# A change to a kernel

A Trainium2 kernel in raw Bass. Each change is traced through the code before it is run; then its result is given, and at the end why.

## The inputs

From the reference program:

~~~python
D_MODEL = 1024
BATCH = 1
SEQ = 1024
DEPTH = 1
DEC_BATCH = 8
DEC_SEQ = 4
PAST_LEN = 1024
PAGE_SIZE = 128
NSA_HEADS = 8
NSA_GROUPS = 2
NSA_HPG = NSA_HEADS // NSA_GROUPS
HEAD_DIM = 64
CMP_STRIDE = 16
CMP_LEN = 2 * CMP_STRIDE
CMP_HID = HEAD_DIM
SLC_BLOCK = 64
N_SEL = 16
WINDOW = 512
Q_BLOCK = 128
GLA_HEADS = 4
GLA_DK = 64
GLA_DV = 128
GLA_GATE_RANK = 16
GLA_TAU = 16.0
GLA_CHUNK = 64
D_FF = -(-8 * D_MODEL // (3 * 256)) * 256
EPS = 1e-6
NSA_Q = NSA_HEADS * HEAD_DIM
NSA_KV = 2 * NSA_GROUPS * HEAD_DIM
NSA_GATE = 3 * NSA_HEADS
GLA_QK = GLA_HEADS * GLA_DK
GLA_V = GLA_HEADS * GLA_DV
SPLIT_SIZES = (NSA_Q, NSA_KV, NSA_KV, NSA_KV, NSA_GATE, GLA_QK, GLA_QK, GLA_V, GLA_GATE_RANK, GLA_V, 2 * D_MODEL)
SPLIT_POINTS = tuple(int(s) for s in np.cumsum(SPLIT_SIZES)[:-1])
D_IN = sum(SPLIT_SIZES)
kernel_name = 'hybrid_nsa_gla_adaln_decoder_step'
~~~

The reference program's inputs, by name, type and shape:

~~~text
x_prompt: float32 [1, 1024, 1024]
x_sample: float32 [8, 4, 1024]
cache_cmp_kv: float32 [1, 80, 128, 2, 2, 64]
cache_slc_kv: float32 [1, 80, 128, 2, 2, 64]
state_win_kv: float32 [1, 8, 512, 2, 2, 64]
state_gla: float32 [1, 8, 4, 64, 128]
page_table: int32 [8, 8]
c_prompt: float32 [1, 1024]
c_sample: float32 [8, 1024]
w_ada: float32 [1, 1024, 6144]
b_ada: float32 [1, 6144]
g_pre_mix: float32 [1, 1024]
g_post_mix: float32 [1, 1024]
w_in: float32 [1, 1024, 4904]
cmp_w1_k: float32 [1, 2048, 64]
cmp_b1_k: float32 [1, 64]
cmp_w2_k: float32 [1, 64, 64]
cmp_pe_k: float32 [1, 32, 64]
cmp_w1_v: float32 [1, 2048, 64]
cmp_b1_v: float32 [1, 64]
cmp_w2_v: float32 [1, 64, 64]
cmp_pe_v: float32 [1, 32, 64]
w_gla_a2: float32 [1, 16, 256]
b_gla_a: float32 [1, 256]
gla_norm_g: float32 [1, 128]
w_nsa_o: float32 [1, 512, 1024]
w_gla_o: float32 [1, 512, 1024]
w_out: float32 [1, 1024, 1024]
g_pre_ffn: float32 [1, 1024]
g_post_ffn: float32 [1, 1024]
w_ff_gate: float32 [1, 1024, 2816]
w_ff_up: float32 [1, 1024, 2816]
w_ff_down: float32 [1, 2816, 1024]
~~~

## The kernel

This version passes the check below. Parts that the changes do not touch are left out, as marked.

~~~python
from contextlib import ExitStack
import numpy as np
import concourse.bacc as bacc
import concourse.bass as bass
from concourse import mybir
from concourse.bass_utils import run_bass_kernel_spmd
F32 = mybir.dt.float32
I32 = mybir.dt.int32
ALU = mybir.AluOpType
ACT = mybir.ActivationFunctionType
X = mybir.AxisListType.X
P = 128
D = 1024
KD = D // P
SEQ = 1024
QT = SEQ // P
NB = 8
DS = 4
ST = NB * DS
T = SEQ + ST
TT = QT + 1
NW = T // 3
# ... lines 23 to 30 left out
GDK = 64
GDV = 128
GH = 4
RANK = 16
CH = 64
# ... lines 36 to 38 left out
EPS = 1e-6
# ... lines 40 to 57 left out
Z_Q, Z_KC, Z_KS, Z_KW, Z_QG, Z_KG, Z_VC, Z_VS, Z_VW, Z_VG, ZU = 0, 4, 5, 6, 7, 9, 11, 12, 13, 14, 18
# ... lines 59 to 61 left out
HALF = T // 2
# ... lines 63 to 76 left out
def allocate(nc, ctx):
# ... lines 78 to 81 left out
    def sem(name):
        return nc.alloc_semaphore(name)
    m.sb, m.sem = sb, sem
    m.ps = ctx.enter_context(nc.psum_tensor("ps", [P, 8, 512], F32))
# ... lines 86 to 89 left out
    at = [sum(sizes[:i]) for i in range(6)]
    m.big = sb("big", [P, at[5]])
    m.zT = m.big[:, 0:at[1]].rearrange("p (u t) -> p u t", t=T)
    m.oglaT = m.big[:, at[1]:at[2]].rearrange("p (h t) -> p h t", t=T)
    m.vg = m.big[:, at[2]:at[3]].rearrange("p (i h v) -> p i h v", i=TT, h=GH)
# ... lines 95 to 107 left out
    m.ident = sb("ident", [P, P])
    m.acc = sb("acc", [P, T])
# ... lines 110 to 123 left out
    m.tail = z[:, Z_TAIL * T:ZU * T]
# ... lines 125 to 131 left out
    m.B = [ogf[:, p * T:(p + 1) * T] for p in range(2)]
# ... lines 133 to 155 left out
        ins = pe.matmul(out, w[:, k, :], rhs(k), start=first and k == 0, stop=last and k == nk - 1)
# ... lines 157 to 167 left out
def ada_product(pe, m, pair, bank=7):
    for k in range(KD):
        q = 32 * (k % 4)
        ins = pe.matmul(m.ps[q:q + 32, bank, 0:2 * P], m.cT[:, k, :], m.ring[:, 2 * pair:2 * pair + 2, k, :],
                        start=k < 4, stop=k >= KD - 4)
    return ins
def ada_turn(pe, m, bank=7, rows=None):
    rows = m.ada_rows if rows is None else rows
    for c in range(2):
        ins = pe.matmul(m.ps[:, bank, 256 + c * NCOND:256 + (c + 1) * NCOND], rows[:, c * P:(c + 1) * P], m.fold[:, :],
                        start=True, stop=True)
    return ins
def ada_keep(act, m, unit, bank=7):
    return act.activation(m.modT[:, bass.ds(unit, 2), :],
                          m.ps[:, bank, 256:256 + 2 * NCOND].rearrange("p (u c) -> p u c", c=NCOND), ACT.Copy)
def ada_rows(act, m, bank=7, rows=None):
# ... lines 184 to 205 left out
    act.activation(u, u, ACT.Tanh, scale=0.7978845608028654).then_inc(g_act, 1)
# ... lines 207 to 215 left out
def stage_prepare(m, I, O):
    nc, ps = m.nc, m.ps
# ... lines 218 to 222 left out
    ss, ms, rec, rstd = (m.work[:, 3432 + 16 * i:3432 + 16 * i + TT] for i in range(4))
# ... lines 224 to 242 left out
    NP = NB // 2
# ... lines 244 to 257 left out
    with nc.Block() as block:
# ... lines 259 to 379 left out
        def _(act):
# ... lines 381 to 395 left out
            def square(i, n):
                act.wait_ge(sq_done, i)
                act.activation(junk[0:n, :].unsqueeze(1), xs[0:n, bass.ds(i, 1), :], ACT.Square,
                               accum_out=ss[0:n, bass.ds(i, 1)]).then_inc(sq_done, 1)
# ... lines 400 to 521 left out
def stage_project(m, I, O):
    nc, ps = m.nc, m.ps
# ... lines 524 to 586 left out
    with nc.Block() as block:
# ... lines 588 to 610 left out
        def _(pool):
            pool.dma_start(O["win_s"][0].rearrange("b t a g d -> b t (a g d)")[:, 0:WIN - DS],
                           I["state_win_kv"][0].rearrange("b t a g d -> b t (a g d)")[:, DS:WIN]).then_inc(
# ... lines 614 to 626 left out
            for u in range(PAIRS):
# ... lines 628 to 635 left out
                pool.tensor_tensor(q.s2, q.s1, q.a11, ALU.subtract).then_inc(left, 1)
                pool.tensor_tensor(q.s3, q.a11, q.a21, ALU.subtract).then_inc(left, 1)
# ... lines 638 to 640 left out
                pool.tensor_tensor(q.s4, q.a12, q.s2, ALU.subtract).then_inc(left, 1)
# ... lines 642 to 737 left out
        def _(act):
# ... lines 739 to 749 left out
            for u in range(PAIRS):
                b = 2 * bank(u, "P1")
                act.wait_ge(made, 7 * u + 1)
                act.activation(quarter(u, 1, 0), ps[:, b:b + 2, 0:NH], ACT.Copy).then_inc(copied, 1)
            for i in range(TT):
# ... lines 755 to 758 left out
                act.activation(kst[0:n, i % NS], ps[0:n, 3 * (i % 2)].rearrange("p (c n) -> p c n", c=4),
                               ACT.Copy).then_inc(rows_act, 1)
        @block.vector
        def _(dve):
            dve.wait_ge(ones_set, 1)
            dve.tensor_tensor(t1, b12, b11, ALU.subtract).then_inc(right, 1)
            dve.wait_ge(right, 1)
            dve.tensor_tensor(t2, b22, t1, ALU.subtract).then_inc(right, 1)
# ... lines 767 to 775 left out
            dve.tensor_tensor(t3, b22, b12, ALU.subtract).then_inc(right, 1)
            dve.wait_ge(soft_step, 6)
            dve.scalar_tensor_tensor(out=lg[:, 0:2048], in0=lg[:, 0:2048], scalar=0.0, in1=soft[:, 0:2048], op0=ALU.min,
                                     op1=ALU.subtract).then_inc(lg_ok, 1)
            dve.scalar_tensor_tensor(out=lg[0:ST, 2048:2304], in0=lg[0:ST, 2048:2304], scalar=0.0,
                                     in1=soft[0:ST, 2048:2304], op0=ALU.min, op1=ALU.subtract).then_inc(lg_ok, 1)
            dve.wait_ge(lg_ok, 2)
            dve.wait_ge(right, 2)
            dve.tensor_tensor(t4, b21, t2, ALU.subtract).then_inc(right, 1)
# ... lines 785 to 788 left out
            for u in range(PAIRS):
# ... lines 790 to 800 left out
                if u < 2:
                    b = 2 * bank(u, "cum")
                    dve.wait_ge(cum_mm, u + 1)
                    dve.tensor_copy(m.B[u][:, 0:SEQ], ps[:, b:b + 2, :].rearrange("p a b -> p (a b)")).then_inc(b_ok, 1)
                if u == 2:
                    dve.wait_ge(cum_mm, 3)
                    for q in range(2):
                        ins = dve.tensor_copy(m.B[q][:, SEQ:T], ps[:, 2 * bank(u, "cum"), q * ST:(q + 1) * ST])
                    ins.then_inc(b_ok, 1)
            for i in range(TT):
# ... lines 811 to 818 left out
                dve.tensor_copy(m.vg[0:n, i], ps[0:n, b + 2, :].rearrange("p (c n) -> p c n", c=4)).then_inc(
# ... lines 820 to 822 left out
    ins = pool.affine_select(out=ap, in_=ap, compare_op=ALU.is_ge, fill=0.0, base=base, pattern=pattern,
                             channel_multiplier=mult)
    return ins
def recurrence_masks(pool, m, cst):
    M12, mS, bm = m.mask_pair, m.mask_new, m.batch_mask
# ... lines 828 to 830 left out
    for ins in (pool.memset(M12, 0.0), pool.memset(mS, 1.0), pool.memset(bm, 1.0)):
        ins.then_inc(cst, 1)
        n += 1
    pool.wait_ge(cst, n)
    pool.memset(m1, 1.0).then_inc(cst, 1)
    pool.memset(m2[:, :, 1, :], 1.0).then_inc(cst, 1)
    n += 2
    pool.wait_ge(cst, n)
    first = [(m1.rearrange("p (c t) -> p c t", c=4), [[32, 4], [1, 32]], 0, -1),
             (m2[:, :, 1, :], [[-64, 2], [0, 32]], 0, 1),
             (mS.rearrange("p (c t) -> p c t", c=8), [[4, 8], [1, 4]], 0, -1),
             (bm, [[-4, 8]], 0, 1)]
    second = [(m1.rearrange("p (c t) -> p c t", c=4), [[-32, 4], [0, 32]], 0, 1),
              (m2[:, :, 1, :], [[64, 2], [0, 32]], 31, -1),
              (mS.rearrange("p (c t) -> p c t", c=8), [[-4, 8], [0, 4]], 0, 1),
              (bm, [[4, 8]], 3, -1)]
    for group in (first, second):
        for ap, pattern, base, mult in group:
            keep(pool, cst, ap, pattern, base, mult).then_inc(cst, 1)
            n += 1
        pool.wait_ge(cst, n)
def stage_gla(m, I, O):
    nc, ps = m.nc, m.ps
# ... lines 854 to 886 stand in the diff
    w1k = first_layer_in_ring(m)
    ada_used, ada_row, ada_kept = (m.sem("middle_modulation_used"), m.sem("middle_modulation_rows"),
# ... lines 889 to 896 stand in the diff
            def units(*pairs):
                for j in pairs:
                    sp.wait_ge(ada_used, j - 1)
# ... lines 900 to 909 stand in the diff
            for x, name in enumerate(("slc_s", "win_s")):
# ... lines 911 to 949 stand in the diff
        @block.tensor
        def _(pe):
            pairs = iter(range(NM))
            def ada(n):
                for _ in range(n):
                    j = next(pairs)
                    if j:
                        pe.wait_ge(ada_row, j)
                        ada_turn(pe, m, MB, m.mid_rows)
# ... lines 959 to 983 stand in the diff
                pe.wait_ge(s_done, 32 * p + 32)
                def scores(i):
                    tok = slice(i * P, (i + 1) * P)
                    for c, (a, b) in enumerate(((Kd, Qd), (Ko, Qo))):
                        for hh in range(2):
                            r = slice(64 * hh, 64 * hh + 64)
# ... lines 990 to 992 left out
                def sums(i):
                    for hh in range(2):
                        for a in range(2):
                            pe.matmul(ps[:, 4 + 2 * (i % 2) + hh, 0:P], am[:, i % 2, (2 * hh + a) * P:(2 * hh + a + 1) * P],
                                      m.vg[:, i, 2 * p + hh, :], start=a == 0, stop=False)
                    for c in range(2):
                        for hh in range(2):
                            r = slice(64 * hh, 64 * hh + 64)
                            bank = 4 + 2 * (i % 2) + hh
# ... lines 1002 to 1025 stand in the diff
                ins.then_inc(smp_own, 1)
                pe.wait_ge(smp_own, p + 1)
                for b in range(NB):
# ... lines 1029 to 1043 stand in the diff
                if i >= 4:
                    pe.wait_ge(ow, i - 3)
                for h in range(GH):
                    ins = pe.transpose(ps[:, i % 4, h * P:h * P + n], m.vg[0:n, i, h, :], m.ident[0:n, 0:n])
                ins.then_inc(oT, 1)
# ... lines 1049 to 1054 stand in the diff
                    act.wait_ge(ada_used, j + 1)
# ... lines 1056 to 1102 stand in the diff
                act.activation(m.oglaT[:, :, i * P:i * P + n], ps[:, i % 4, :].rearrange("p (h t) -> p h t", h=GH)[:, :, 0:n],
                               ACT.Copy, scale=m.vecT[:, V_GNORM:V_GNORM + 1]).then_inc(ow, 1)
        @block.vector
        def _(dve):
            steps = [0]
            def chain(ins):
                steps[0] += 1
                ins.then_inc(own, 1)
                dve.wait_ge(own, steps[0])
            def blocks(a, n, lo=0, hi=SEQ):
                return a[:, lo:hi].rearrange("p (c t) -> p c t", t=n)
# ... lines 1114 to 1162 stand in the diff
                    if i >= 2:
                        dve.wait_ge(o_mm, QT * p + i - 1)
                    dve.scalar_tensor_tensor(out=am[:, i % 2].rearrange("p (h x) -> p h x", h=2),
# ... lines 1166 to 1214 stand in the diff
    kt = [m.work[:, 1024 * i:1024 * (i + 1)].rearrange("p (t n) -> p t n", t=CS) for i in range(2)]
    x, u, h = ([m.work[:, 2048 + 128 * i + 64 * kv:2048 + 128 * i + 64 * kv + 63] for kv in range(2)] for i in range(3))
    w_set, w_ok = m.sem("prompt_block_diagonal_zeroed"), m.sem("prompt_value_weights_in")
    kt_done, cmp_mm = m.sem("prompt_tokens_laid_out"), m.sem("prompt_compress_sums")
    g_act, g_dve, out_mm = m.sem("prompt_gelu_by_act"), m.sem("prompt_gelu_by_dve"), m.sem("prompt_compressed_products")
    with nc.Block() as block:
# ... lines 1221 to 1253 left out
        def _(act):
            act.activation(kt[1].rearrange("p t n -> p n t"),
                           m.zT[:, Z_VC, 0:SEQ].rearrange("p (n t) -> p n t", t=CS), ACT.Copy).then_inc(kt_done, 1)
# ... lines 1257 to 1259 left out
        def _(dve):
            dve.wait_ge(kt_done, 1)
            dve.tensor_copy(kt[0].rearrange("p t n -> p n t"),
                            m.zT[:, Z_KC, 0:SEQ].rearrange("p (n t) -> p n t", t=CS)).then_inc(kt_done, 1)
# ... lines 1264 to 1270 left out
def stage_samples(m, I, O):
    nc, ps = m.nc, m.ps
    W, tail = m.work, m.tail
    RB = 2 * HP * DS
    BQ = P // RB
    NQ = NB // BQ
    kv = m.past
    kv_in = [m.past_in, [m.sem(f"past_of_quad1_in_buffer{b}") for b in range(BQ)]]
    assert NQ == 2
    gateB = m.vgf[:, 4096:4480].rearrange("p (k h t) -> p k h t", k=3, h=HP)
    kw = [m.zT[:, Z_KC, 512 * i:512 * (i + 1)].rearrange("p (j c) -> p j c", c=GD) for i in range(2)]
    KT = [tail[:, 1024 * i:1024 + 1024 * i] for i in range(2)]
    S = tail[:, 2048:3104]
    PT = tail[:, 3104:4256].rearrange("p (j r) -> p j r", r=P)
# ... lines 1285 to 1301 left out
    NJ = NSLC - 2
# ... lines 1303 to 1309 left out
    pT, pt_act, pt_dve, pv, on_ok, oT, gated = (m.sem("probabilities_turned"), m.sem("turned_by_act"),
# ... lines 1311 to 1325 left out
    with nc.Block() as block:
# ... lines 1327 to 1366 left out
        def _(pe):
            pairs = iter(range(NA))
            def ada(n):
                for _ in range(n):
                    j = next(pairs)
                    if j:
                        pe.wait_ge(rows_ok, j)
                        ada_turn(pe, m)
                    for c in range(2):
                        if j < 2:
                            pe.wait_ge(ada_first[2 * j + c], 16)
                        else:
                            pe.wait_ge(ada_in[2 * (j % 2) + c], 16 * (j // 2))
                    ada_product(pe, m, j % 2).then_inc(ada_used, 2)
# ... lines 1381 to 1388 left out
            def turn_keys(q, br, b):
                n = kn(q, br, b)
                if br == 1:
                    pe.wait_ge(kv_in[q][b], 16 * NPAGE)
                else:
                    pe.wait_ge(k_in[b % 2], 16 * (2 * q + b // 2 + 1))
                for j in range(KJ[br]):
                    ins = pe.transpose(ps[:, 3 + 2 * (n % 2) + j // 4, (j % 4) * P:(j % 4 + 1) * P],
                                       kv[b][:, j, 0:GD] if br == 1 else kw[b % 2][:, j, :], m.ident[:, :])
                ins.then_inc(kT, 1)
            for r, (q, br) in enumerate(seq):
# ... lines 1400 to 1455 left out
                pe.transpose(ps[:, 2, 2 * P:3 * P], on, m.ident[:, :]).then_inc(oT, 1)
# ... lines 1457 to 1459 left out
        def _(act):
            pairs = iter(range(NA))
            def ada(n):
                for _ in range(n):
                    j = next(pairs)
                    act.wait_ge(ada_used, 2 * j + 2)
                    if j:
                        ada_keep(act, m, FIRST_LATE + 2 * j - 2)
                    ada_rows(act, m).then_inc(rows_ok, 1)
            for r, (q, br) in enumerate(seq):
# ... lines 1470 to 1480 left out
                act.activation(S[:, 0:L], ps[:, 0, 0:63] if br == 0 else S[:, 0:L], ACT.Exp, bias=nmx,
                               accum_out=den).then_inc(ex, 1)
# ... lines 1483 to 1495 left out
            def chain(ins):
                steps[0] += 1
                ins.then_inc(c_own, 1)
                dve.wait_ge(c_own, steps[0])
# ... lines 1500 to 1589 left out
    for ap, pattern, base, mult in ((past[:, 1024 - P:1024], [[-1, P]], 0, 1), (win[:, 0:P], [[1, P]], -1, -1),
                                    (win[:, 4 * P:5 * P], [[-1, P]], 0, 1), (cm, [[P, QT], [-CS, 64]], 1 - CL, 1)):
        pool.affine_select(out=ap, in_=ap, compare_op=ALU.is_ge, fill=NEG, base=base, pattern=pattern,
                           channel_multiplier=mult).then_inc(done, 1)
def stage_attention(m, I, O):
    nc, ps = m.nc, m.ps
    W, tail, vgf = m.work, m.tail, m.vgf
# ... lines 1597 to 1684 left out
    with nc.Block() as block:
# ... lines 1686 to 1803 left out
        def _(act):
# ... lines 1805 to 1807 left out
            def exponentials(y, g):
# ... lines 1809 to 1820 left out
                act.activation(Pb[e % 3][:, g, 0:n], row(y, g, n), ACT.Exp, scale=-1.0, bias=nmx[e % 4][g],
                               accum_out=den8[k % 2][:, i:i + 1]).then_inc(ex, 1)
# ... lines 1823 to 1853 left out
        def _(dve):
            steps = [0]
            def chain(ins):
                steps[0] += 1
                ins.then_inc(own, 1)
                dve.wait_ge(own, steps[0])
# ... lines 1860 to 1908 left out
            def output(y):
                h, half = y[0], y[2] // 4
# ... lines 1911 to 1945 left out
def stage_merge(m, I, O):
    nc, ps = m.nc, m.ps
# ... lines 1948 to 1969 left out
    NJ, NC, NP = 11, 5, 11
# ... lines 1971 to 2193 left out
def stage_mix(m, I, O):
    nc, ps = m.nc, m.ps
    u0, l0 = m.used, m.loads
    R = m.rest
    rst, ones = R[:, 0:T], R[:, T:T + P]
    sq = [R[:, T + P + NW * b:T + P + NW * (b + 1)] for b in range(4)]
# ... lines 2200 to 2204 left out
    x_in, summed, bank = m.sem("x_rows_in"), m.sem("mix_tile_summed"), [m.sem(f"mix_bank_free{b}") for b in range(6)]
# ... lines 2206 to 2328 left out
            def chain(ins):
                steps[0] += 1
                ins.then_inc(own, 1)
                dve.wait_ge(own, steps[0])
# ... lines 2333 to 2387 left out
def stage_ffn_up(m, I, O):
    nc, ps = m.nc, m.ps
# ... lines 2390 to 2413 left out
    with nc.Block() as block:
# ... lines 2415 to 2513 left out
        def _(pool):
            pool.sem_inc(gated, 1)
            def sums(q, n, load, it=None):
                at = (lambda k: 4 * n + k) if it is None else (lambda k: it * 8 + (4 * n + k))
# ... lines 2518 to 2569 left out
def stage_ffn_down(m, I, O):
    nc, ps = m.nc, m.ps
# ... lines 2572 to 2576 left out
    sq = [spare[:, 1024 + HALF * i:1024 + HALF * (i + 1)].rearrange("p (h t) -> p h t", h=2) for i in range(2)]
# ... lines 2578 to 2717 left out
            def chain(ins):
                chained[0] += 1
                ins.then_inc(own, 1)
                dve.wait_ge(own, chained[0])
# ... lines 2722 to 2810 left out
def build(nc, I, O, probe=None, upto=len(STAGES)):
# ... lines 2812 to 2819 left out
def kernel(**inputs):
    nc = bacc.Bacc("TRN2", target_bir_lowering=False, num_devices=1)
    arrays, I, O = {}, {}, {}
# ... lines 2823 to 2825 left out
        I[name] = nc.dram_tensor("in_" + name, a.shape, mybir.dt.from_np(a.dtype), kind="ExternalInput").ap()
    for name, shape in OUTS:
        O[name] = nc.dram_tensor("out_" + name, shape, F32, kind="ExternalOutput").ap()
# ... lines 2829 to 2831 left out
~~~

## The check

Each version is built for the chip and then run in the instruction-level simulator with its race detector on. The run must end, and the outputs must be finite and agree with the reference within bounds. A version can fail by a data race, a semaphore race, a deadlock, NaN or inf, wrong values, a read of memory that it has not written, or a refusal by the build. The simulator fills memory that was never written with NaN and refuses most reads of bytes that still belong to an earlier tile. The race detector takes semaphore waits and drains, with what follows from them, as order. Queue order serves between TensorE's matmuls and transposes, except in the row-tile case below; on another engine it does not order a compute instruction's write after an earlier compute instruction's read, whatever the distance. It also counts as data races, when nothing orders them, two engines on one PSUM bank and 32-partition quadrant, reads included; two matmuls from different row tiles of one tiling mode into one bank and quadrant; and two Pool instructions in which different Q7 cores both read or both write the same 16 partitions, the cores being counted from each operand's start partition. A wait on an engine's compute instruction covers its earlier compute instructions. Most reads of SBUF or PSUM bytes last written under another tensor's name are refused, padding included.

## Change 1, to the kernel above

~~~diff
--- before.py
+++ after.py
@@ -854,33 +854,38 @@
     tail = m.zT[:, Z_TAIL:ZU, :].rearrange("p a b -> p (a b)")
     ogf = m.oglaT[:, :, :].rearrange("p a b -> p (a b)")
     W = m.work
-    D2 = [tail[:, i * T:(i + 1) * T] for i in range(2)]
     S = tail[:, 0:17 * GDV].rearrange("p (c v) -> p c v", v=GDV)
-    E2 = [tail[:, 2176 + i * T:2176 + (i + 1) * T] for i in range(2)]
+    S0 = [tail[:, 2176 + 1024 * p:3200 + 1024 * p].rearrange("p (b v) -> p b v", v=GDV) for p in range(2)]
     kl = tail[:, 4288:4288 + 2048].rearrange("p (i c k) -> p i c k", i=QT, c=2)
-    sqb = [tail[:, 4288 + 512 * i:4288 + 512 * i + 512] for i in range(2)]
-    S0 = E2[0][:, 0:NB * GDV].rearrange("p (b v) -> p b v", v=GDV)
     B = m.B
     Qd, Kd = ogf[:, 2 * T:3 * T], ogf[:, 3 * T:4 * T]
     Qo, Ko = W[:, 0:T], W[:, T:2 * T]
+    KL = m.acc[:, :]
     am = W[:, 2112:2112 + 1024].rearrange("p (b x) -> p b x", b=2)
+    square = W[:, 3136:3264]
     M12, mS, bm = m.mask_pair, m.mask_new, m.batch_mask
     eiB = W[:, 3848:3848 + 288]
     amS = W[0:ST, 4136:4200]
-    decay = W[:, 4200:4224]
-    ss, ms, rec, rstd = (W[:, 64 * i:64 * i + TT * GH] for i in range(4))
-    klB = kl[0:ST].rearrange("p i c k -> p (i c) k")[:, 0:NB, :]
-    klS = W[0:ST, 2112:2112 + P]
-    s0_in, gla_out = m.sem("sample_states_in"), m.sem("gla_states_stored")
+    decay = [W[:, 4200:4224], W[:, 4308:4332]]
+    ss, rstd = W[:, 4224:4260], W[:, 4272:4308]
+    NP = QT * GH
+    sqS = W[0:ST, 0:512]
+    klB = [B[p][0:ST, 0:1024].rearrange("p (b k) -> p b k", b=NB) for p in range(2)]
+    s0_in = [m.sem(f"sample_states_in{p}") for p in range(2)]
+    st_out, s0_out = m.sem("gla_states_stored"), m.sem("sample_states_stored")
     cst = m.sem("gla_masks_steps")
+    far_ready, far_e, far_done = m.sem("exponents_to_chunk_end"), m.sem("factors_to_chunk_end"), m.sem("state_keys_decayed")
     d_ready, e_ready, m_done, own = (m.sem("decay_exponents"), m.sem("decay_factors"), m.sem("operands_decayed"),
                                      m.sem("gla_vector_steps"))
     kl_T, kl_done, kv_mm, s_done = (m.sem("keys_transposed"), m.sem("keys_copied"), m.sem("state_products"),
                                     m.sem("states_advanced"))
     a_mm, a_done, o_mm, o_done = m.sem("gla_scores"), m.sem("gla_scores_masked"), m.sem("gla_sums"), m.sem("gla_kept")
-    smp, smp_pe, zeroed = m.sem("sample_vector_steps"), m.sem("sample_products"), m.sem("halves_zeroed")
-    smp_own = m.sem("sample_scores_applied")
-    sq, nrm, nrm_own, oT, ow = (m.sem("gla_squares"), m.sem("gla_rstd"), m.sem("gla_norm_steps"), m.sem("gla_transposed"),
+    smp_sc, ams_ok, ei_ok, klb_ok = (m.sem("sample_scores"), m.sem("sample_scores_masked"), m.sem("sample_queries_spread"),
+                                     m.sem("sample_keys_spread"))
+    smp_add, smp_own, smp_out, smp_kept, s0_done = (m.sem("sample_state_products"), m.sem("sample_scores_applied"),
+                                                    m.sem("sample_outputs_summed"), m.sem("sample_outputs_kept"),
+                                                    m.sem("sample_states_advanced"))
+    sq, nrm, rt, oT, ow = (m.sem("gla_squares"), m.sem("gla_mean_squares"), m.sem("gla_rstd"), m.sem("gla_transposed"),
                            m.sem("gla_written"))
     scaled = m.sem("gla_scaled")
     w1_zero, w1_in = m.sem("first_layer_zeroed"), m.sem("first_layer_in")
@@ -889,8 +894,9 @@
                                    m.sem("middle_modulation_kept"))
     values_out = m.sem("value_rows_stored")
     MB, NM = 2, MIDDLE // 2
-    START, STATES = (4, 4), (5, 11)
-    assert NM == sum(START) + 2 * len(STATES)
+    START, STATES = (2, 1), ((1, 4, 7, 10, 13), (2, 5, 8, 11))
+    assert NM == sum(START) + sum(map(len, STATES))
+    per = [START[p] + len(STATES[p]) for p in range(2)]
     with nc.Block() as block:
         @block.sync
         def _(sp):
@@ -900,10 +906,14 @@
                     for c in range(2):
                         slot = 2 * (j % 2) + c
                         load_ada_unit(sp, m, I, EARLY + 2 * j + c, slot, m.mid_in[slot])
+            for p in range(2):
+                sp.dma_start(S0[p], I["state_gla"][0].rearrange("b (q h) k v -> q (h k) b v", q=2)[p]).then_inc(
+                    s0_in[p], 16)
             units(2, 3)
             v = m.vtm[:, 0:QT, 0, :]
             sp.dma_start(O["slc_p"][0, 0].rearrange("(i p) a g d -> p i (a g d)", p=P)[:, :, GD:2 * GD], v).then_inc(
                 values_out, 16)
+            units(4, 5, 6)
             v = m.vtm[:, QT - WIN // P:QT, 1, :]
             sp.dma_start(O["win_p"][0, 0].rearrange("(i p) a g d -> p i (a g d)", p=P)[:, :, GD:2 * GD], v).then_inc(
                 values_out, 16)
@@ -911,39 +921,37 @@
                 to = O[name][0].rearrange("b t a g d -> b t (a g d)")
                 to = to[:, WIN - DS:WIN, GD:2 * GD] if name == "win_s" else to[:, :, GD:2 * GD]
                 sp.dma_start(to, m.vtm[0:ST, QT, x, :]).then_inc(values_out, 16)
-            units(4, 5)
+            units(7, 8)
             for p in range(2):
-                sp.wait_ge(m_done, 6 * p + 6)
-                sp.dma_start(S0, I["state_gla"][0].rearrange("b (q h) k v -> q (h k) b v", q=2)[p]).then_inc(s0_in, 16)
-                if p == 0:
-                    units(6, 7)
                 sp.wait_ge(s_done, (p + 1) * 32)
                 sp.dma_start(O["gla_p"][0, 0].rearrange("(q h) k v -> q (h k) v", q=2)[p], S[:, 16, :]).then_inc(
-                    gla_out, 16)
+                    st_out, 16)
                 if p:
                     sp.wait_ge(w1_zero, 2)
                     for g in range(2):
                         load_first_layer(sp, I["cmp_w1_k"], w1k, g, w1_in)
-                sp.wait_ge(smp, p * 8 + 8)
-                sp.dma_start(O["gla_s"][0].rearrange("b (q h) k v -> q (h k) b v", q=2)[p], S0).then_inc(gla_out, 16)
+                sp.wait_ge(s0_done, 2 * p + 2)
+                sp.dma_start(O["gla_s"][0].rearrange("b (q h) k v -> q (h k) b v", q=2)[p], S0[p]).then_inc(s0_out, 16)
                 if p == 0:
-                    units(8, 9, 10, 11)
-            sp.wait_ge(gla_out, 64)
+                    units(9, 10, 11)
+            sp.wait_ge(st_out, 32)
+            sp.wait_ge(s0_out, 32)
             sp.wait_ge(w1_in, 32)
             sp.wait_ge(values_out, 64)
         @block.gpsimd
         def _(pool):
             pool.memset(Qo[:, 0:SEQ].rearrange("p (c h t) -> p c h t", h=2, t=32)[:, :, 0, :], 0.0).then_inc(cst, 1)
-            pool.memset(eiB, 0.0).then_inc(cst, 1)
+            pool.wait_ge(cst, 1)
+            pool.memset(kl[0:64, :, 1, :], 0.0).then_inc(cst, 1)
+            pool.memset(kl[64:128, :, 0, :], 0.0).then_inc(cst, 1)
+            pool.wait_ge(cst, 3)
             for done, value in zip(m.rows_out, m.rows_stored):
                 pool.wait_ge(done, value)
             pool.memset(Ko[:, 0:SEQ].rearrange("p (c h t) -> p c h t", h=2, t=32)[:, :, 1, :], 0.0).then_inc(cst, 1)
-            pool.wait_ge(cst, 3)
-            for p in range(2):
-                if p:
-                    pool.wait_ge(smp, 8)
-                pool.memset(kl[0:64, :, 1, :], 0.0).then_inc(zeroed, 1)
-                pool.memset(kl[64:128, :, 0, :], 0.0).then_inc(zeroed, 1)
+            pool.wait_ge(cst, 4)
+            pool.memset(eiB, 0.0).then_inc(cst, 1)
+            pool.wait_ge(cst, 5)
+            pool.memset(ss, 1.0).then_inc(cst, 1)
             pool.wait_ge(ada_used, NM)
             for g in range(2):
                 pool.memset(w1k[64 * g:64 * g + 64, :, 64 - 64 * g:128 - 64 * g], 0.0).then_inc(w1_zero, 1)
@@ -959,25 +967,31 @@
                     for c in range(2):
                         pe.wait_ge(m.mid_in[2 * (j % 2) + c], 16 * (j // 2 + 1))
                     ada_product(pe, m, j % 2, MB).then_inc(ada_used, 1)
+            def turn_keys(p):
+                pe.wait_ge(far_done, p + 1)
+                for i in range(QT):
+                    pe.transpose(ps[:, i // 4, (i % 4) * P:(i % 4 + 1) * P], KL[:, i * P:(i + 1) * P], m.ident[:, :])
+                pe.transpose(ps[0:ST, 3, 2 * P:3 * P], KL[:, SEQ:T], m.ident[:, :]).then_inc(kl_T, 1)
+            ada(START[0])
+            turn_keys(0)
             for p in range(2):
-                ada(START[p])
-                q, k = m.zT[:, Z_QG + p, :], m.zT[:, Z_KG + p, :]
-                pe.wait_ge(m_done, 6 * p + 6)
-                for i in range(QT):
-                    ins = pe.transpose(ps[:, i // 4, (i % 4) * P:(i % 4 + 1) * P], k[:, i * P:(i + 1) * P], m.ident[:, :])
-                ins.then_inc(kl_T, 1)
-                pe.wait_ge(kl_done, 5 * p + 4)
+                q = m.zT[:, Z_QG + p, :]
+                if p:
+                    ada(START[1])
+                    pe.wait_ge(smp_kept, 1)
+                    pe.wait_ge(s0_done, 2)
+                pe.wait_ge(kl_done, 4 * p + 4)
                 for j in range(2 * QT):
                     if j >= 4:
                         pe.wait_ge(s_done, 32 * p + 2 * (j - 4) + 2)
                     pe.matmul(ps[:, 4 + j % 4, 0:256], kl[:, j // 2, j % 2, :],
                               m.vg[:, j // 2, 2 * p:2 * p + 2, :].rearrange("p h v -> p (h v)"),
                               start=True, stop=True).then_inc(kv_mm, 1)
-                    if j in STATES:
+                    if j in STATES[p]:
                         ada(1)
                     else:
                         pe.matmul(ps[:, 3, 0:P], m.ident[:, :], m.ident[:, :], start=True, stop=True)
-                pe.wait_ge(ada_row, (p + 1) * NM // 2)
+                pe.wait_ge(ada_row, sum(per[:p + 1]))
                 if p:
                     ada_turn(pe, m, MB, m.mid_rows).then_inc(ada_used, 1)
                     pe.wait_ge(ada_kept, NM)
@@ -1002,24 +1016,36 @@
                             ins = pe.matmul(ps[64 * c:64 * c + 64, bank, 0:P],
                                             q[r, i * P + 64 * c:i * P + 64 * c + 64], S[r, 2 * i + c, :], start=False, stop=True)
                     ins.then_inc(o_mm, 1)
+                pe.wait_ge(m_done, 5 * p + 5)
+                for hh in range(2):
+                    r = slice(64 * hh, 64 * hh + 64)
+                    ins = pe.matmul(ps[0:ST, 6 + hh, 0:ST], Kd[r, SEQ:T], Qd[r, SEQ:T], start=True, stop=True)
+                ins.then_inc(smp_sc, 1)
                 scores(0)
+                pe.wait_ge(klb_ok, p + 1)
                 for i in range(QT):
                     if i + 1 < QT:
                         if i >= 1:
                             pe.wait_ge(a_done, QT * p + i)
                         scores(i + 1)
                     pe.wait_ge(a_done, QT * p + i + 1)
+                    if i == 1:
+                        pe.wait_ge(ams_ok, p + 1)
                     if i >= 2:
                         pe.wait_ge(o_done, QT * p + i - 1)
                     sums(i)
+                if p == 0:
+                    turn_keys(1)
+                pe.wait_ge(o_done, QT * p + QT - 1)
+                for b in range(NB):
+                    for hh in range(2):
+                        ins = pe.matmul(ps[64 * hh:64 * hh + 64, 4 + b // 4, (b % 4) * P:(b % 4 + 1) * P],
+                                        klB[p][:, b, 64 * hh:64 * hh + 64], m.vg[0:ST, QT, 2 * p + hh, :],
+                                        start=True, stop=True)
+                ins.then_inc(smp_add, 1)
                 pe.wait_ge(o_done, QT * p + QT)
-                pe.transpose(ps[0:ST, 0, 0:P], k[:, SEQ:T], m.ident[:, :])
-                for hh in range(2):
-                    r = slice(64 * hh, 64 * hh + 64)
-                    ins = pe.matmul(ps[0:ST, 1 + hh, 0:ST], Kd[r, SEQ:T], Qd[r, SEQ:T], start=True, stop=True)
-                ins.then_inc(smp_pe, 1)
-                pe.wait_ge(smp, 8 * p + 4)
-                pe.wait_ge(s0_in, 16 * p + 16)
+                pe.wait_ge(ei_ok, p + 1)
+                pe.wait_ge(s0_in[p], 16)
                 for hh in range(2):
                     ins = pe.matmul(ps[0:ST, 6 + hh, 0:P], amS[:, hh * ST:(hh + 1) * ST], m.vg[0:ST, QT, 2 * p + hh, :],
                                     start=True, stop=False)
@@ -1029,15 +1055,8 @@
                     for hh in range(2):
                         r = slice(64 * hh, 64 * hh + 64)
                         out = ps[0:ST, 6 + hh, 0:P]
-                        ins = pe.matmul(out, eiB[r, b * ST:(b + 1) * ST], S0[r, b, :], start=False, stop=b == NB - 1)
-                ins.then_inc(smp_pe, 1)
-                for b in range(NB):
-                    for hh in range(2):
-                        ins = pe.matmul(ps[64 * hh:64 * hh + 64, 4 + b // 4, (b % 4) * P:(b % 4 + 1) * P],
-                                        klB[:, b, 64 * hh:64 * hh + 64], m.vg[0:ST, QT, 2 * p + hh, :],
-                                        start=True, stop=True)
-                ins.then_inc(smp_pe, 1)
-                pe.wait_ge(smp, 8 * p + 8)
+                        ins = pe.matmul(out, eiB[r, b * ST:(b + 1) * ST], S0[p][r, b, :], start=False, stop=b == NB - 1)
+                ins.then_inc(smp_out, 1)
             for i in range(TT):
                 n = P if i < QT else ST
                 pe.wait_ge(scaled, i + 1)
@@ -1049,6 +1068,7 @@
         @block.scalar
         def _(act):
             pairs = iter(range(NM))
+            half = lambda a, h: a[:, 0:SEQ].rearrange("p (c h t) -> p c h t", h=2, t=32)[:, :, h, :]
             def ada(n):
                 for _ in range(n):
                     j = next(pairs)
@@ -1056,47 +1076,57 @@
                     if j:
                         ada_keep(act, m, EARLY + 2 * j - 2, MB).then_inc(ada_kept, 1)
                     ada_rows(act, m, MB, m.mid_rows).then_inc(ada_row, 1)
+            def far(p):
+                act.wait_ge(far_ready, p + 1)
+                act.activation(KL, KL, ACT.Exp).then_inc(far_e, 1)
+                act.activation(decay[p][:, 0:16], B[p][:, 0:SEQ].rearrange("p (c t) -> p c t", t=CH)[:, :, CH - 1],
+                               ACT.Exp).then_inc(e_ready, 1)
+                act.activation(decay[p][:, 16:24], B[p][:, SEQ:T].rearrange("p (c t) -> p c t", t=DS)[:, :, DS - 1],
+                               ACT.Exp).then_inc(e_ready, 1)
+            far(0)
             for p in range(2):
-                half = lambda a, h: a[:, 0:SEQ].rearrange("p (c h t) -> p c h t", h=2, t=32)[:, :, h, :]
-                rows_after = {1: 1, 3: 1, 5: 2}
-                for x, (dr, md, out, inp, sign) in enumerate((
-                        (3 * p + 1, 6 * p, E2[0], D2[0], 1.0), (3 * p + 1, 6 * p, E2[1], D2[0], -1.0),
-                        (3 * p + 2, 6 * p + 1, half(E2[0], 1), half(D2[1], 1), 1.0),
-                        (3 * p + 2, 6 * p + 2, half(E2[1], 0), half(D2[1], 0), -1.0),
-                        (3 * p + 2, 6 * p + 3, E2[0], B[p], 1.0), (3 * p + 3, 6 * p + 4, E2[1], D2[0], 1.0))):
-                    act.wait_ge(d_ready, dr)
-                    if md:
-                        act.wait_ge(m_done, md)
-                    act.activation(out, inp, ACT.Exp, scale=sign).then_inc(e_ready, 1)
-                    if x < 5:
-                        ada(rows_after.get(x, 0))
-                act.activation(decay[:, 0:16], B[p][:, 0:SEQ].rearrange("p (c t) -> p c t", t=CH)[:, :, CH - 1],
-                               ACT.Exp).then_inc(e_ready, 1)
-                act.activation(decay[:, 16:24], B[p][:, SEQ:T].rearrange("p (c t) -> p c t", t=DS)[:, :, DS - 1],
-                               ACT.Exp).then_inc(e_ready, 1)
-                ada(rows_after[5])
-                act.wait_ge(kl_T, p + 1)
-                act.wait_ge(zeroed, 2 * p + 2)
-                for c in range(2):
-                    for g in range(2):
-                        r = slice(64 * c, 64 * c + 64)
-                        act.activation(kl[r, 4 * g:4 * g + 4, c, :], ps[r, g, :].rearrange("p (i k) -> p i k", i=4),
-                                       ACT.Copy).then_inc(kl_done, 1)
-                ada(len(STATES))
+                if p == 0:
+                    ada(1)
+                act.wait_ge(d_ready, 3 * p + 1)
+                act.activation(Kd, Qd, ACT.Exp, scale=-1.0).then_inc(e_ready, 1)
+                act.wait_ge(e_ready, 7 * p + 3)
+                act.activation(Qd, Qd, ACT.Exp).then_inc(e_ready, 1)
+                if p:
+                    act.wait_ge(kl_T, p + 1)
+                    for c in range(2):
+                        for g in range(2):
+                            r = slice(64 * c, 64 * c + 64)
+                            act.activation(kl[r, 4 * g:4 * g + 4, c, :], ps[r, g, :].rearrange("p (i k) -> p i k", i=4),
+                                           ACT.Copy).then_inc(kl_done, 1)
+                act.wait_ge(d_ready, 3 * p + 2)
+                act.activation(half(Qo, 1), half(Qo, 1), ACT.Exp).then_inc(e_ready, 1)
+                act.wait_ge(d_ready, 3 * p + 3)
+                act.activation(half(Ko, 0), half(Ko, 0), ACT.Exp, scale=-1.0).then_inc(e_ready, 1)
+                if p == 0:
+                    ada(1)
+                    act.wait_ge(kl_T, p + 1)
+                    act.wait_ge(cst, 3)
+                    for c in range(2):
+                        for g in range(2):
+                            r = slice(64 * c, 64 * c + 64)
+                            act.activation(kl[r, 4 * g:4 * g + 4, c, :], ps[r, g, :].rearrange("p (i k) -> p i k", i=4),
+                                           ACT.Copy).then_inc(kl_done, 1)
+                act.activation(B[p], B[p], ACT.Exp).then_inc(e_ready, 1)
+                ada(per[p] - (START[0] if p == 0 else 0))
                 if p:
                     act.wait_ge(ada_used, NM + 1)
                     ada_keep(act, m, EARLY + 2 * NM - 2, MB).then_inc(ada_kept, 1)
-                act.wait_ge(smp, 8 * p + 8)
-                act.sem_inc(kl_done, 1)
-            for i in range(TT):
-                n = P if i < QT else ST
-                if i >= 2:
-                    act.wait_ge(nrm, i - 1)
-                act.wait_ge(smp, 16)
-                act.activation(sqb[i % 2][0:n], m.vg[0:n, i].rearrange("p h v -> p (h v)"), ACT.Square).then_inc(sq, 1)
-            act.wait_ge(nrm, TT + 2)
-            act.activation(rstd, rec, ACT.Sqrt).then_inc(sq, 1)
-            act.wait_ge(sq, TT + 1)
+                for i in range(QT):
+                    act.wait_ge(o_done, QT * p + i + 1)
+                    for hh in range(2):
+                        act.activation(square, m.vg[:, i, 2 * p + hh, :], ACT.Square,
+                                       accum_out=ss[:, GH * i + 2 * p + hh:GH * i + 2 * p + hh + 1]).then_inc(sq, 1)
+                    if p == 0 and i == 4:
+                        far(1)
+            act.wait_ge(nrm, 2)
+            act.activation(rstd[:, 0:NP], ss[:, 0:NP], ACT.Sqrt).then_inc(rt, 1)
+            act.wait_ge(nrm, 5)
+            act.activation(rstd[:, NP:NP + GH], ss[:, NP:NP + GH], ACT.Sqrt).then_inc(rt, 1)
             for i in range(TT):
                 n = P if i < QT else ST
                 act.wait_ge(oT, i + 1)
@@ -1114,49 +1144,90 @@
             def at(a, n, t, lo=0, hi=SEQ):
                 v = blocks(a, n, lo, hi)
                 return v[:, :, t:t + 1].to_broadcast([P, v.shape[1], n])
+            half = lambda a, h: a[:, 0:SEQ].rearrange("p (c h t) -> p c h t", h=2, t=32)[:, :, h, :]
+            def far(p):
+                b = B[p]
+                dve.tensor_tensor(blocks(KL, CH), at(b, CH, CH - 1), blocks(b, CH), ALU.subtract)
+                chain(dve.tensor_tensor(blocks(KL, DS, SEQ, T), at(b, DS, DS - 1, SEQ, T), blocks(b, DS, SEQ, T),
+                                        ALU.subtract))
+                dve.sem_inc(far_ready, 1)
+            def state_keys(p):
+                dve.wait_ge(far_e, p + 1)
+                dve.tensor_tensor(KL, KL, m.zT[:, Z_KG + p, :], ALU.mult).then_inc(far_done, 1)
+            def near(p):
+                b = B[p]
+                dve.tensor_tensor(blocks(Qd, 32), blocks(b, 32), at(b, 32, 15), ALU.subtract)
+                chain(dve.tensor_tensor(blocks(Qd, DS, SEQ, T), blocks(b, DS, SEQ, T), at(b, DS, 0, SEQ, T),
+                                        ALU.subtract))
+            def bound(p):
+                dve.tensor_scalar(Qd, Qd, -40.0, 40.0, ALU.max, ALU.min).then_inc(d_ready, 1)
+            def middle(p):
+                b = B[p]
+                if p == 0:
+                    dve.wait_ge(cst, 4)
+                mid = at(b, CH, 31)[:, :, 0:32]
+                dve.tensor_tensor(half(Qo, 1), half(b, 1), mid, ALU.subtract).then_inc(d_ready, 1)
+                dve.tensor_tensor(half(Ko, 0), half(b, 0), mid, ALU.subtract).then_inc(d_ready, 1)
+            def operand(p, x):
+                q, k = m.zT[:, Z_QG + p, :], m.zT[:, Z_KG + p, :]
+                dve.wait_ge(e_ready, 7 * p + (4, 4, 5, 6, 7)[x])
+                if x == 0:
+                    dve.scalar_tensor_tensor(out=Qd, in0=Qd, scalar=GDK ** -0.5, in1=q, op0=ALU.mult,
+                                             op1=ALU.mult).then_inc(m_done, 1)
+                elif x == 1:
+                    dve.tensor_tensor(Kd, Kd, k, ALU.mult).then_inc(m_done, 1)
+                elif x == 2:
+                    dve.scalar_tensor_tensor(out=half(Qo, 1), in0=half(Qo, 1), scalar=GDK ** -0.5, in1=half(q, 1),
+                                             op0=ALU.mult, op1=ALU.mult).then_inc(m_done, 1)
+                elif x == 3:
+                    dve.tensor_tensor(half(Ko, 0), half(Ko, 0), half(k, 0), ALU.mult).then_inc(m_done, 1)
+                else:
+                    dve.wait_ge(m_done, 5 * p + 3)
+                    dve.scalar_tensor_tensor(out=q, in0=B[p], scalar=GDK ** -0.5, in1=q, op0=ALU.mult,
+                                             op1=ALU.mult).then_inc(m_done, 1)
+            def spread_queries(p):
+                dve.wait_ge(m_done, 5 * p + 5)
+                if p == 0:
+                    dve.wait_ge(cst, 5)
+                dve.tensor_copy(eiB.rearrange("p (b x) -> p b x", x=ST + DS)[:, :, 0:DS],
+                                m.zT[:, Z_QG + p, SEQ:T].rearrange("p (b s) -> p b s", s=DS)).then_inc(ei_ok, 1)
+            def spread_keys(p):
+                dve.wait_ge(kl_T, p + 1)
+                dve.tensor_tensor(klB[p], ps[0:ST, 3, 2 * P:3 * P].unsqueeze(1).to_broadcast([ST, NB, P]),
+                                  bm.unsqueeze(2).to_broadcast([ST, NB, P]), ALU.mult).then_inc(klb_ok, 1)
+            def sample_outputs(p):
+                dve.wait_ge(smp_out, p + 1)
+                dve.tensor_copy(m.vg[0:ST, QT, 2 * p:2 * p + 2, :], ps[0:ST, 6:8, 0:P]).then_inc(smp_kept, 1)
+            def sample_states(p):
+                chain(dve.tensor_tensor(S0[p], S0[p], decay[p][:, 16:24].unsqueeze(2).to_broadcast([P, NB, GDV]),
+                                        ALU.mult))
+                for g in range(2):
+                    dve.tensor_tensor(S0[p][:, 4 * g:4 * g + 4, :], S0[p][:, 4 * g:4 * g + 4, :],
+                                      ps[:, 4 + g, :].rearrange("p (b v) -> p b v", b=4), ALU.add).then_inc(s0_done, 1)
+            far(0)
+            near(0)
+            state_keys(0)
+            bound(0)
+            middle(0)
+            operand(0, 0)
+            operand(0, 1)
             for p in range(2):
-                b, q, k = B[p], m.zT[:, Z_QG + p, :], m.zT[:, Z_KG + p, :]
-                if p:
-                    dve.wait_ge(e_ready, 8)
-                    dve.wait_ge(gla_out, 32)
-                dve.tensor_tensor(blocks(D2[0], 32), blocks(b, 32), at(b, 32, 15), ALU.subtract)
-                chain(dve.tensor_tensor(blocks(D2[0], DS, SEQ, T), blocks(b, DS, SEQ, T), at(b, DS, 0, SEQ, T),
-                                        ALU.subtract))
-                dve.tensor_scalar(D2[0], D2[0], -40.0, 40.0, ALU.max, ALU.min).then_inc(d_ready, 1)
-                dve.tensor_tensor(blocks(D2[1], CH), blocks(b, CH), at(b, CH, 31), ALU.subtract).then_inc(d_ready, 1)
-                dve.wait_ge(e_ready, 8 * p + 1)
-                dve.scalar_tensor_tensor(out=Qd, in0=E2[0], scalar=GDK ** -0.5, in1=q, op0=ALU.mult,
-                                         op1=ALU.mult).then_inc(m_done, 1)
-                dve.wait_ge(e_ready, 8 * p + 2)
-                dve.tensor_tensor(Kd, E2[1], k, ALU.mult).then_inc(m_done, 1)
-                dve.tensor_tensor(blocks(D2[0], CH), at(b, CH, CH - 1), blocks(b, CH), ALU.subtract)
-                chain(dve.tensor_tensor(blocks(D2[0], DS, SEQ, T), at(b, DS, DS - 1, SEQ, T), blocks(b, DS, SEQ, T),
-                                        ALU.subtract))
-                dve.sem_inc(d_ready, 1)
-                half = lambda a, h: a[:, 0:SEQ].rearrange("p (c h t) -> p c h t", h=2, t=32)[:, :, h, :]
-                dve.wait_ge(e_ready, 8 * p + 3)
-                if p == 0:
-                    dve.wait_ge(cst, 3)
-                dve.scalar_tensor_tensor(out=half(Qo, 1), in0=half(E2[0], 1), scalar=GDK ** -0.5, in1=half(q, 1),
-                                         op0=ALU.mult, op1=ALU.mult).then_inc(m_done, 1)
-                dve.wait_ge(e_ready, 8 * p + 4)
-                dve.tensor_tensor(half(Ko, 0), half(E2[1], 0), half(k, 0), ALU.mult).then_inc(m_done, 1)
-                dve.wait_ge(m_done, 6 * p + 4)
-                dve.wait_ge(e_ready, 8 * p + 5)
-                dve.scalar_tensor_tensor(out=q, in0=E2[0], scalar=GDK ** -0.5, in1=q, op0=ALU.mult,
-                                         op1=ALU.mult).then_inc(m_done, 1)
-                dve.wait_ge(e_ready, 8 * p + 6)
-                dve.tensor_tensor(k, E2[1], k, ALU.mult).then_inc(m_done, 1)
-                dve.wait_ge(e_ready, 8 * p + 8)
+                late = {1: lambda: operand(p, 2), 3: lambda: operand(p, 3), 5: lambda: operand(p, 4),
+                        7: lambda: spread_queries(p), 8: lambda: spread_keys(p)}
+                dve.wait_ge(e_ready, 7 * p + 2)
                 chain(dve.memset(S[:, 0, :], 0.0))
                 for j in range(2 * QT):
                     dve.wait_ge(kv_mm, 2 * QT * p + j + 1)
+                    if p and j == 2 * QT - 1:
+                        dve.wait_ge(st_out, 16)
                     for hh in range(2):
                         r = slice(64 * hh, 64 * hh + 64)
-                        ins = dve.scalar_tensor_tensor(out=S[r, j + 1, :], in0=S[r, j, :], scalar=decay[r, j:j + 1],
+                        ins = dve.scalar_tensor_tensor(out=S[r, j + 1, :], in0=S[r, j, :], scalar=decay[p][r, j:j + 1],
                                                        in1=ps[r, 4 + j % 4, hh * P:(hh + 1) * P], op0=ALU.mult,
                                                        op1=ALU.add)
                         ins.then_inc(s_done, 1)
+                    if j in late:
+                        late[j]()
                     dve.wait_ge(s_done, 32 * p + 2 * j + 2)
                 def mask(i):
                     dve.wait_ge(a_mm, QT * p + i + 1)
@@ -1166,49 +1237,59 @@
                                              in0=ps[:, 2 * (i % 2):2 * (i % 2) + 2, 0:2 * P], scalar=3e38,
                                              in1=M12.rearrange("p k t -> p (k t)").unsqueeze(1).to_broadcast([P, 2, 2 * P]),
                                              op0=ALU.min, op1=ALU.mult).then_inc(a_done, 1)
+                dve.wait_ge(smp_sc, p + 1)
+                dve.tensor_tensor(amS.rearrange("p (h t) -> p h t", h=2), ps[0:ST, 6:8, 0:ST],
+                                  mS.unsqueeze(1).to_broadcast([ST, 2, ST]), ALU.mult).then_inc(ams_ok, 1)
                 for i in range(QT + 1):
                     if i < QT:
                         mask(i)
+                    elif p == 0:
+                        near(1)
                     if i:
                         dve.wait_ge(o_mm, QT * p + i)
                         dve.tensor_copy(m.vg[:, i - 1, 2 * p:2 * p + 2, :],
                                         ps[:, 4 + 2 * ((i - 1) % 2):6 + 2 * ((i - 1) % 2), 0:P]).then_inc(
                                             o_done, 1)
-                dve.wait_ge(smp_pe, 3 * p + 1)
-                dve.tensor_copy(klS, ps[0:ST, 0, 0:P]).then_inc(smp, 1)
-                dve.tensor_tensor(amS.rearrange("p (h t) -> p h t", h=2),
-                                  ps[0:ST, 1:3, 0:ST],
-                                  mS.unsqueeze(1).to_broadcast([ST, 2, ST]), ALU.mult).then_inc(smp, 1)
-                dve.tensor_copy(eiB.rearrange("p (b x) -> p b x", x=ST + DS)[:, :, 0:DS],
-                                q[:, SEQ:T].rearrange("p (b s) -> p b s", s=DS)).then_inc(smp, 1)
-                dve.wait_ge(smp, 8 * p + 3)
-                dve.wait_ge(kv_mm, 2 * QT * (p + 1))
-                dve.tensor_tensor(klB, klS.unsqueeze(1).to_broadcast([ST, NB, P]), bm.unsqueeze(2).to_broadcast([ST, NB, P]),
-                                  ALU.mult).then_inc(smp, 1)
-                dve.wait_ge(smp_pe, 3 * p + 3)
-                dve.tensor_copy(m.vg[0:ST, QT, 2 * p:2 * p + 2, :],
-                                ps[0:ST, 6:8, 0:P]).then_inc(smp, 1)
-                dve.tensor_tensor(S0, S0, decay[:, 16:24].unsqueeze(2).to_broadcast([P, NB, GDV]), ALU.mult).then_inc(smp, 1)
-                dve.wait_ge(smp, 8 * p + 6)
-                for g in range(2):
-                    dve.tensor_tensor(S0[:, 4 * g:4 * g + 4, :], S0[:, 4 * g:4 * g + 4, :],
-                                      ps[:, 4 + g, :].rearrange("p (b v) -> p b v", b=4), ALU.add).then_inc(smp, 1)
-            chain(dve.memset(ss, 1.0))
-            for i in range(TT):
-                n = P if i < QT else ST
-                dve.wait_ge(sq, i + 1)
-                dve.tensor_reduce(ss[0:n, i * GH:(i + 1) * GH], sqb[i % 2][0:n].rearrange("p (h v) -> p h v", h=GH),
-                                  X, ALU.add).then_inc(nrm, 1)
-            dve.wait_ge(nrm, TT)
-            dve.tensor_scalar(ms, ss, 1.0 / GDV, EPS, ALU.mult, ALU.add).then_inc(nrm, 1)
-            dve.wait_ge(nrm, TT + 1)
-            dve.reciprocal(rec, ms).then_inc(nrm, 1)
-            dve.wait_ge(sq, TT + 1)
-            for i in range(TT):
+                    if p == 0 and i == 3:
+                        far(1)
+                    if p == 0 and i == 6:
+                        state_keys(1)
+                if p == 0:
+                    bound(1)
+                    middle(1)
+                    operand(1, 0)
+                    sample_outputs(0)
+                    dve.wait_ge(smp_add, 1)
+                    sample_states(0)
+                    operand(1, 1)
+            dve.wait_ge(sq, 4 * QT)
+            dve.tensor_scalar(ss[:, 0:NP], ss[:, 0:NP], 1.0 / GDV, EPS, ALU.mult, ALU.add).then_inc(nrm, 1)
+            dve.wait_ge(nrm, 1)
+            dve.reciprocal(ss[:, 0:NP], ss[:, 0:NP]).then_inc(nrm, 1)
+            def scale(i):
                 n = P if i < QT else ST
                 dve.tensor_tensor(m.vg[0:n, i], m.vg[0:n, i],
                                   rstd[0:n, i * GH:(i + 1) * GH].unsqueeze(2).to_broadcast([n, GH, GDV]),
                                   ALU.mult).then_inc(scaled, 1)
+            sample_outputs(1)
+            dve.wait_ge(smp_kept, 2)
+            v = m.vg[0:ST, QT].rearrange("p h v -> p (h v)")
+            chain(dve.tensor_tensor(sqS, v, v, ALU.mult))
+            s = ss[0:ST, NP:NP + GH]
+            dve.tensor_reduce(s, sqS.rearrange("p (h v) -> p h v", h=GH), X, ALU.add).then_inc(nrm, 1)
+            dve.wait_ge(nrm, 3)
+            dve.tensor_scalar(ss[:, NP:NP + GH], ss[:, NP:NP + GH], 1.0 / GDV, EPS, ALU.mult, ALU.add).then_inc(nrm, 1)
+            dve.wait_ge(nrm, 4)
+            dve.reciprocal(ss[:, NP:NP + GH], ss[:, NP:NP + GH]).then_inc(nrm, 1)
+            dve.wait_ge(rt, 1)
+            for i in range(4):
+                scale(i)
+            dve.wait_ge(smp_add, 2)
+            sample_states(1)
+            for i in range(4, QT):
+                scale(i)
+            dve.wait_ge(rt, 2)
+            scale(QT)
 def stage_compress(m, I, O):
     nc, ps = m.nc, m.ps
     w1 = [first_layer_in_ring(m), m.tail[:, 0:4096].rearrange("p (t h) -> p t h", h=P)]
~~~

### Trace

1. The diff in order:
   - Names: D2 and E2 go. S0 becomes two buffers in `tail`. KL is `m.acc`. `square` is W[3136:3264], decay[1] is W[4308:4332], ss and rstd are W[4224:4308], and klB lies in B[p]. Semaphores are renamed and split.
   - START becomes (2,1), and STATES becomes two tuples.
   - SP: both state loads come early; stores wait on `s0_done` and `st_out`.
   - Pool: masks for `kl` are zeroed once, and memsets wait on `cst`.
   - PE: `turn_keys` writes banks 0, 1 and bank 3 columns 256:384. Sample scores go to banks 6 and 7 before `scores(0)`. Sample state products go to banks 4 and 5.
   - ACT: exponentials run in place, squares use accum_out, and `far(1)` sits at i == 4.
   - DVE: helper functions, with some run inside the state loop through `late`; the norm is rewritten.

2. Counts. NM == 3 + 5 + 4 = 12, so MIDDLE would be 24. The old sum was 8 + 4 = 12, so the assertion holds. per = [7, 5]. ACT calls in p=0: 1 + 1 + (7-2) = 7; in p=1: 5. They match PE's 2+5 and 1+4.

3. Does the start deadlock? DVE: `far(0)` increments far_ready to 1. ACT `far(0)` gives far_e 1 and e_ready 2. PE's `ada(2)`: pair 0 raises ada_used to 1, ACT's `ada(1)` gives ada_row 1, and pair 1 follows. DVE `state_keys(0)` waits on far_e 1 and gives far_done; `bound` gives d_ready 1 and `middle` 2 and 3 after cst 4. ACT reaches e_ready 3, and Qd's Exp waits for 3 and gives 4. `operand(0, 0)` waits on 4. ACT then gives 5 and 6, does `ada(1)` once ada_used is 2, and copies to `kl` after kl_T 1 and cst 3, giving kl_done 4. `B[p]` Exp gives 7. Nothing here waits on something later. The pool's `rows_out` wait depends on left-out lines.

4. Operand order in the first half. Kd is read from Qd by ACT, then Qd is overwritten in place after `act.wait_ge(e_ready, 7 * p + 3)`, so that write-after-read is closed. For p=1 the values are 10, and `far(1)` supplies 8 and 9 first, all from ACT's queue. `spread_keys` writes klB[p] into B[p], last read by `operand(p, 4)`; `spread_queries` has waited on m_done 5p+5, which closes it.

5. The Pool's neighbours. Qo's memset starts at partition 0 on all cores; kl[64:128] counts cores from 64, so core 0 would share partitions 64-79 with Qo's core 4. `pool.wait_ge(cst, 1)` orders them. The kl pair covers disjoint partitions. `wait_ge(cst, 3)` precedes Ko.

6. Bank use in the state loop. PE writes kv products to banks 4-7, `ada` uses MB = 2, and where j is not in STATES[p] it issues `pe.matmul(ps[:, 3, 0:P], m.ident[:, :], m.ident[:, :], ...)`, writing bank 3 on all four quadrants. That line is unchanged. What is new is that bank 3 now also holds the sample keys: `pe.transpose(ps[0:ST, 3, 2 * P:3 * P], ...)`, read by `spread_keys`: `dve.tensor_tensor(klB[p], ps[0:ST, 3, 2 * P:3 * P]...)`. ST = 32, so the read is quadrant 0 of bank 3.

7. When does the read run? It sits in `late` at key 8, after `dve.wait_ge(kv_mm, 9)` for p=0. That wait covers kv matmul j=8 and the PE instructions before it, so dummies up to j=6 are behind it. (j=7 is in STATES[0], so it has none.) The dummy of j=8 follows kv matmul 8, and 8 is not in (1, 4, 7, 10, 13), so it is issued right after the matmul that released DVE.

8. Does some PE wait hold the dummies until the read is done? PE waits `s_done >= 2 * (j - 4) + 2`. For j=9 that is 12, which DVE's j=5 supplies; for j=12 it is 18, from DVE's j=8 state steps, issued ahead of the read. Only j=13 needs 20, from DVE's j=9 steps, queued behind the read. So the dummies of j = 8, 9, 11 and 12 have no order against `spread_keys`. The DVE wait `kl_T` only orders the transpose before the read.

9. Could differing columns (0:128 against 256:384) excuse it? The Trainium skill's PSUM page says collisions are by bank and 32-partition quadrant, not by address, a TensorE write against a VectorE read included. The check's own race rule says the same. The columns do not help.

10. A middle trip of p=1: STATES[1] is (2, 5, 8, 11), so at j=8 an `ada` stands in place of the dummy, but j = 9, 10 and 12 issue dummies. PE's waits there are 32 + 12, 32 + 14 and 32 + 18, none needing the read. The same conflict returns.

11. Remaining places. ACT's two `activation(square, ...)` per tile write the same 128 columns with no wait between them; only `o_done` is waited on. Elsewhere `square` in stage_prepare waits on its own `sq_done` before rewriting `junk`. Queue order on ACT is not among the orders the check lists, so this write-after-write is a second suspicion, of the same class and later.

12. Later reuse: `near(1)` rewrites Qd after `mask(7)` has waited on a_mm 8, and `smp_sc` was waited on too, so PE's reads are done. `sample_outputs(0)` waits on smp_out before amS and eiB are rewritten. S[:, 16] is guarded by `st_out` 16 in p=1. SP's `units(9, 10, 11)` follow the p=0 stores; PE's pair 9 in p=1 needs them, and they need only `s0_done` 2, so no cycle appears. The width of `m.work` past column 4224 and the place of `m.mask_pair` are in left-out lines.

13. Weighing. The bank 3 conflict is unordered in both p trips, by printed lines, and comes before the ACT square question. No deadlock or build refusal was found in printed lines. The expected result is a data race on PSUM bank 3, quadrant 0, between PE's dummy matmul and DVE's `spread_keys`.

Verdict before the run: it fails with a data race (chance of passing: 6 in 100).

### Result

The version failed with a data race.

~~~text
PsumBankConflict: PSUM bank conflict (core 0): DVE READ(ps) and the earlier PE WRITE(ps) both use PSUM bank 3, partitions 0-31, and nothing orders them: the earlier instruction is PE instruction #1295 and engine DVE is only synchronized with PE instructions through #1292.
Prior Instruction I-3545 :  PE Matmult out=[dt.float32@ps_set+1536:[[4096, 128], [1, 128]]] in=[dt.float32@ident_set:[[128, 128], [1, 128]], dt.float32@ident_set:[[128, 128], [1, 128]]] start_tensor_calc=True stop_tensor_calc=True tile_size=(128, 128) tile_position=(0, 0) 
Current Instruction I-4297 : DVE TensorTensor wait:S[keys_transposed]>=1 out=[dt.float32@big_set+19008:[[34496, 32], [1, 1024]]] in=[dt.float32@ps_set+1792:[[4096, 32], [0, 8], [1, 128]], dt.float32@big_set+33728:[[34496, 32], [1, 8], [0, 128]]] op=AluOpType.mult  update:S[sample_keys_spread]++1
~~~

## Trying a fix

Steps 6 to 8 found it: I-3545 is the bank 3 dummy matmul, PE #1295, and I-4297 is `spread_keys`, synchronized only through PE #1292. The dummies need a bank already drained by `kl_done`. Also unordered: rewrites of `square` (step 11), and Pool's `ss` memset, `cst` 6.

~~~diff
--- before.py
+++ after.py
@@ -991,5 +991,5 @@
                         ada(1)
                     else:
-                        pe.matmul(ps[:, 3, 0:P], m.ident[:, :], m.ident[:, :], start=True, stop=True)
+                        pe.matmul(ps[:, 0, 0:P], m.ident[:, :], m.ident[:, :], start=True, stop=True)
                 pe.wait_ge(ada_row, sum(per[:p + 1]))
                 if p:
@@ -1119,5 +1119,7 @@
                 for i in range(QT):
                     act.wait_ge(o_done, QT * p + i + 1)
+                    act.wait_ge(cst, 6)
                     for hh in range(2):
+                        act.wait_ge(sq, 2 * (QT * p + i) + hh)
                         act.activation(square, m.vg[:, i, 2 * p + hh, :], ACT.Square,
                                        accum_out=ss[:, GH * i + 2 * p + hh:GH * i + 2 * p + hh + 1]).then_inc(sq, 1)
~~~

Bank 0's key reads end before `kl_done` 4p+4, and its next writer is PE's `scores(0)`, so the dummies meet no reader. Each square waits for its predecessor's count. `cst` 6 puts the `ss` memset before `accum_out` and, through PE's last `ada_used`, before Pool's `w1k` memsets on other cores. Pool needs nothing from these ACT steps, so no cycle appears. The remaining risk is a W overlap with masks placed in left-out lines. Chance of passing: 77 in 100.

The patched version passed the check.

The pass confirms the three mends together; none was run alone, nor was the patched version run on a chip. The bank change cures the conflict and gives up no overlap; bank 1 would serve as well. `act.wait_ge(cst, 6)` repeats for each tile though once suffices; raising DVE's `dve.wait_ge(cst, 5)` to 6 is another place. "PE's last `ada_used`" is wrong: Pool waits for NM = 12, while `ada_turn` raises a thirteenth. "Pool needs nothing from these ACT steps" is too wide: its wait for `ada_used` 12 does follow them, as that order requires. There is no cycle because this wait stands after the `ss` memset, and no printed wait before that memset needs them; the `rows_out` waits rest on left-out lines.

## Why change 1 failed

The deciding rule, conflict by bank and 32-partition quadrant whatever the columns, is in the check and in the Trainium skill's PSUM page. Before the change these dummies were harmless: the keys were transposed into banks 0 and 1, and no printed line read bank 3 during the state loop. By that page a chip is harmed when the accesses overlap: `PSUM_COLLISION` and wrong data for the reader.

The trace in hindsight. Steps 6 to 8 decided it and hold; the failing run settles the bank question for p=0. The p=1 case in step 10 was never reached unpatched.

Step 12 is false in "they need only `s0_done` 2": SP also waits for `s_done` 32, and `units` waits for `ada_used` ≥ j - 1, which is 8 for pair 9. Pairs 7 and 8 are loaded earlier, so no cycle follows.

Step 11's unordered writes of `square` are ordered in the patched version by a wait on `sq`. Step 5 missed that `pool.memset(ss, 1.0)` raises `cst` to 6 and that no engine waited for that value before ACT's `accum_out` wrote `ss`. Nor did anything order that memset before Pool's `w1k` memset from partition 64, in which other cores write the same partitions. The patched version's wait for `cst` 6 orders both. Neither fault was run separately.

Step 1 is false in "stores wait on `s0_done` and `st_out`": the `gla_p` store waits on `s_done` and raises `st_out`, which SP waits for at its end and DVE at j=15 of p=1. Step 3's `rows_out` and step 12's widths rested on left-out lines.

To carry over. When a change parks data in a PSUM bank for a later read, list every access by another engine to that bank and quadrant, whatever its columns, that can run before the read has ended, dummy matmuls in unchanged lines included. Check that each is ordered before or after the read; one that is issued after the matmul that released the reader needs an order too.
